# A change to a kernel

A Trainium2 kernel in raw Bass. Each change is traced through the code before it is run; then its result is given, and at the end why.

## The inputs

From the reference program:

~~~python
D_MODEL = 1024
BATCH = 1
SEQ = 128
DEPTH = 4
DEC_BATCH = 1
DEC_SEQ = 512
PAST_LEN = 128
GRID_W = 64
N_MIXERS = 3
N_ATTN_LAYERS = (DEPTH + 2) // 3
N_RWKV_LAYERS = (DEPTH + 1) // 3
N_POOL_LAYERS = DEPTH // 3
MLA_HEADS = 16
Q_LORA_RANK = 384
KV_LORA_RANK = 256
QK_NOPE_DIM = 64
QK_ROPE_DIM = 32
V_HEAD_DIM = 64
ROPE_THETA = 10000.0
Q_BLOCK = 128
RWKV_HEAD = 64
RWKV_HEADS = D_MODEL // RWKV_HEAD
DECAY_LORA = 64
AAA_LORA = 64
GATE_LORA = 128
RWKV_GN_EPS = 64e-5
POOL_WINDOWS = (2, 4, 8, 16)
POOL_GROUP = D_MODEL // len(POOL_WINDOWS)
D_FF = -(-8 * D_MODEL // (3 * 256)) * 256
ALPHA = (2 * DEPTH) ** 0.25
BETA = (8 * DEPTH) ** -0.25
LN_EPS = 1e-5
RMS_EPS = 1e-6
kernel_name = 'hybrid_mla_rwkv7_pool_diffusion_step'
~~~

The reference program's inputs, by name, type and shape:

~~~text
x_prompt: float32 [1, 128, 1024]
x_sample: float32 [1, 512, 1024]
cache_ckv: float32 [1, 2, 128, 256]
cache_kpe: float32 [1, 2, 128, 32]
state_wkv: float32 [1, 1, 2, 16, 64, 64]
c: float32 [1, 1024]
c_ctx: float32 [1024]
ada_w: float32 [4, 1024, 6144]
ada_b: float32 [4, 6144]
ln_g: float32 [4, 2, 1024]
ln_b: float32 [4, 2, 1024]
ffn_wg: float32 [4, 1024, 2816]
ffn_wu: float32 [4, 1024, 2816]
ffn_wd: float32 [4, 2816, 1024]
mla_wq_a: float32 [2, 1024, 384]
mla_q_norm: float32 [2, 384]
mla_wq_b: float32 [2, 384, 1536]
mla_wkv_a: float32 [2, 1024, 288]
mla_kv_norm: float32 [2, 256]
mla_wkv_b: float32 [2, 256, 2048]
mla_wo: float32 [2, 1024, 1024]
rwkv_mu: float32 [1, 6, 1024]
rwkv_wr: float32 [1, 1024, 1024]
rwkv_wk: float32 [1, 1024, 1024]
rwkv_wv: float32 [1, 1024, 1024]
rwkv_w0: float32 [1, 2, 1024]
rwkv_w1: float32 [1, 2, 1024, 64]
rwkv_w2: float32 [1, 2, 64, 1024]
rwkv_a0: float32 [1, 2, 1024]
rwkv_a1: float32 [1, 2, 1024, 64]
rwkv_a2: float32 [1, 2, 64, 1024]
rwkv_g1: float32 [1, 1024, 128]
rwkv_g2: float32 [1, 128, 1024]
rwkv_k_k: float32 [1, 1024]
rwkv_k_a: float32 [1, 1024]
rwkv_r_k: float32 [1, 16, 64]
rwkv_lnx_g: float32 [1, 1024]
rwkv_lnx_b: float32 [1, 1024]
rwkv_wo: float32 [1, 1024, 1024]
pool_w: float32 [1, 4, 256, 256]
pool_scale: float32 [1, 1024]
~~~

## The kernel

This version passes the check below. Parts that the changes do not touch are left out, as marked.

~~~python
from collections import namedtuple
from contextlib import ExitStack
import numpy as np
import concourse.bass as bass
from concourse import mybir
F32 = mybir.dt.float32
F32R = mybir.dt.float32r
U32 = mybir.dt.uint32
ALU = mybir.AluOpType
ACT = mybir.ActivationFunctionType
AX = mybir.AxisListType
P = 128
D = 1024
KD = D // P
TS, TP = 512, 128
T = TS + TP
HT = T // 2
DEPTH = 4
PAST = 128
GRID_W = 64
HEADS = 16
QR, KVR = 384, 256
NOPE, ROPE, VD = 64, 32, 64
FF = 2816
NF = FF // P
# ... lines 26 to 34 left out
CH = 8
RAW, RS = 3, 4
MIXER = [i % 3 for i in range(DEPTH)]
# ... lines 38 to 54 stand in the diff
CK = 64
NC = T // CK
# ... lines 57 to 67 left out
C_MLA_IN, C_MLA_V, C_MLA_HEADS, C_OUT = 6, 2, HEADS // 2, KD
C_RWKV_LORA, C_RWKV_UP, C_RWKV_RKV = 3, 5, 24
C_POOL = 2
HEADS_AT = C_MLA_IN + C_MLA_V
HEADS_AHEAD = 2
# ... lines 73 to 75 left out
LAYER_BASE = [0]
for _l in range(DEPTH):
    LAYER_BASE.append(LAYER_BASE[-1] + C_MIX[MIXER[_l]] + C_FFN)
NCHUNK = LAYER_BASE[-1]
# ... lines 80 to 100 left out
def unit_source(L, h):
    owed = OWED if L == 0 else 0
# ... lines 103 to 120 left out
MLA_IN = (3, 4, 5, 0, 1, 2)
# ... lines 122 to 167 left out
        self.tile, self.loop, self.owed = 0, None, False
# ... lines 169 to 187 left out
def build(nc, a, o):
    ctx = ExitStack()
    with ctx:
# ... lines 191 to 199 left out
        mods = [sb(f"mod{i}", [P, 48, 2]) for i in range(2)]
# ... lines 201 to 203 left out
        sc_c = sb("silu_c", [P, KD, 2])
# ... lines 205 to 208 left out
        ps = ctx.enter_context(nc.psum_tensor("ps", [P, 8, 512], F32))
# ... lines 210 to 212 left out
        pick = sb("pick", [P, 32])
        lnp = C("lnp").rearrange("p (l s g k) -> p l s g k", l=DEPTH, s=2, g=2)
        adab = C("adab").rearrange("p (l n) -> p l n", l=DEPTH)
# ... lines 216 to 222 left out
        w_land = [sem(f"w_land{i}") for i in range(RAW)]
        w_split = sem("w_split")
        w_hi_done = sem("w_hi_done")
        w_used = sem("w_used")
        w_part = [sem(f"w_part{i}") for i in range(RAW)]
        chain_dve, chain_act, chain_pool = sem("chain_dve"), sem("chain_act"), sem("chain_pool")
        stage_end = sem("stage_end")
        s_init, s_const, s_x = sem("s_init"), sem("s_const"), sem("s_x")
        ada_land = [sem(f"ada_land{i}") for i in range(ADA_SLOTS)]
        unit_land = [sem(f"unit_land{i}") for i in range(2)]
        unit_used, unit_red, unit_sum = sem("unit_used"), sem("unit_red"), sem("unit_sum")
# ... lines 234 to 237 left out
        def scope(fill):
            m = M()
            with ExitStack() as st:
                fill(m, lambda n, s, dt=F32: sb(n, s, dt, st))
            return m
        def f_ada(m, g):
# ... lines 244 to 254 stand in the diff
                m.acc = g(f"f_acc{L}", [P, 2, 512])
            return f
        def f_ln(t):
            def f(m, g):
                g(f"ln_gap{t}", [P, (KD if t % 2 else 2 * KD) * T])
                m.X, m.S = g(f"ln_X{t}", [P, 3, T]), g(f"ln_S{t}", [P, 5, T])
                m.diag = [m.X[:, n, :] for n in range(2)]
            return f
        def f_mla(L):
            def f(m, g):
# ... lines 265 to 282 left out
                m.diag = g(f"m_diag{L}", [P, BLOCKS, P])
                m.neg = g(f"m_neg{L}", [P, 2])
# ... lines 285 to 290 stand in the diff
            m.hset = [(g(f"r_hhi{i}", [P, KD, T], F32R), g(f"r_hlo{i}", [P, KD, T], F32R)) for i in range(2)]
            m.t32 = g("r_t32", [P, 2, T])
# ... lines 293 to 295 left out
        def f_rwb(m, g):
# ... lines 297 to 300 left out
            flat = lambda t: t.rearrange("p a t -> p (a t)").rearrange("p (c a t) -> p c a t", c=NC, a=2)
# ... lines 302 to 348 left out
        def f_pool(m, g):
            m.hhi, m.hlo = g("p_hhi", [P, KD, T], F32R), g("p_hlo", [P, KD, T], F32R)
            m.t32 = g("p_t32", [P, 2, T])
# ... lines 352 to 354 left out
            m.b = g("p_b", [P, 2, T + 64])
            m.cnt = g("p_cnt", [P, 4, T])
# ... lines 357 to 363 stand in the diff
        m_rwa, m_rwc, m_pool = scope(f_rwa), scope(f_rwc), scope(f_pool)
        r_d = nc.dram_tensor("r_scratch", (KD, P, T), F32, kind="Internal").ap()
# ... lines 366 to 386 left out
        q_mla = dict(zip(m_mla, uses("mla", dict(
# ... lines 388 to 404 left out
        def _(sp):
# ... lines 406 to 411 left out
            def stream(first, last):
                n = first
                while n < last:
                    loops = (last - n) // RAW
                    if n >= RAW and n % RAW == 0 and loops > 1:
                        with sp.Fori(0, loops) as i:
                            for u in range(RAW):
                                chunk(u, n, a["w"][i * RAW + (n + u)], i * RAW + (n + u - RAW + 1))
                        n += loops * RAW
                    else:
                        chunk(n % RAW, n, a["w"][n], n - RAW + 1 if n >= RAW else None)
                        n += 1
            def pieces(first, order, n0=0, n1=None):
                for n, runs in enumerate(order[n0:n1], first + n0):
                    if n >= RAW:
                        sp.wait_ge(w_split, n - RAW + 1)
                    k = 0
                    for c, k0, count in runs:
                        sp.dma_start(raw[:, n % RAW, k * P:(k + count) * P], a["w"][first + c][:, k0 * P:(k0 + count) * P]
                                     ).then_inc(w_part[n % RAW] if k else w_land[n % RAW], 16)
                        k += count
            def heads(L):
# ... lines 434 to 450 left out
                def values(j):
# ... lines 452 to 457 left out
                    for h in range(2):
                        n0 = j * P + 64 * h
                        sp.dma_start(m.v[b][HALF[h], :, :], v_d.rearrange("c (f t) n -> t (c f) n", f=2)[:, :, n0:n0 + CK]).then_inc(q.ldv, 16)
# ... lines 461 to 485 left out
                def inverses_in(j):
# ... lines 487 to 489 left out
                    if j >= 1:
                        sp.wait_ge(q.emptied, FILL["X", j - 1])
# ... lines 492 to 508 left out
                sp.dma_start(m.low[0:4 * UNITS, :, :],
                             a["pmask"][0:B, 1, 0:B].unsqueeze(0).to_broadcast([4 * UNITS, B, B])).then_inc(q.const, 16)
                pieces(first, order, len(order) - 1)
                for i in spans():
# ... lines 513 to 537 left out
                    if i == -2:
                        receptances(1)
                        stream(first + len(order), first + len(order) + RAW)
                    if 0 <= i + 1 < PAIRS:
# ... lines 542 to 562 stand in the diff
                else:
                    stream(LAYER_BASE[L], LAYER_BASE[L + 1])
        @block.gpsimd
        def _(pool):
            def split(raw_slot, slot, land, used, n1):
# ... lines 568 to 571 left out
                pool.wait_ge(w_hi_done, n1)
# ... lines 573 to 577 left out
            def stream(first, last):
                for n in range(first, last):
                    split(n % RAW, n % RS, 16 * (n // RAW + 1), n - RS + 1 if n >= RS else None, n + 1)
            def heads():
# ... lines 582 to 623 left out
                def centre(j):
                    pool.wait_ge(q.tmu, j + 1)
                    tt(m.ys[:, :, :], m.ys[:, :, :], m.mu[:, :].unsqueeze(2).to_broadcast(CC), ALU.subtract).then_inc(q.cen, 1)
# ... lines 627 to 654 left out
                tt(v[:, :, :], v[:, :, :], m.bon[FINAL % 4][:, :].unsqueeze(2).to_broadcast(CC), ALU.mult).then_inc(q.vb, 1)
            def attention(L):
                m, q = m_mla[L], q_mla[L]
                chunk = LAYER_BASE[L] + HEADS_AT + HEADS_AHEAD
# ... lines 659 to 662 left out
                def diagonal(j, u):
                    pool.wait_ge(q.rec, q.at.rec + 5 * j + u // 2 + 1)
                    if j:
# ... lines 666 to 671 stand in the diff
                    for u in range(BLOCKS):
                        diagonal(j, u)
                lo_part(HEADS // 2 - 1)
            mixed = MIXER.index(1)
            heads_at = LAYER_BASE[mixed] + C_RWKV_LORA + C_RWKV_UP + C_RWKV_RKV
            stream(0, HEADS_AT + HEADS_AHEAD)
            attention(0)
            stream(HEADS_AT + HEADS_AHEAD + HEADS // 2, LAYER_BASE[mixed])
            landed, order = [0] * RAW, rwkv_chunks()
            def rwkv_pieces(n0, n1):
                for n, runs in enumerate(order[n0:n1], LAYER_BASE[mixed] + n0):
                    if len(runs) > 1:
                        landed[n % RAW] += 16 * (len(runs) - 1)
                        pool.wait_ge(w_part[n % RAW], landed[n % RAW])
# ... lines 686 to 698 left out
        def _(pe):
# ... lines 700 to 702 left out
            def panel(KT, hi, lo, b, ready=None, between=None):
                for kt in range(KT):
# ... lines 705 to 710 left out
                    for w, r in ((wh, hi(kt)), (wl, hi(kt)), (wh, lo(kt))):
                        for h in range(2):
                            last = mm(ps[:, 2 * b + h, 0:HT], w, r[:, h * HT:(h + 1) * HT],
# ... lines 714 to 717 left out
            def ada():
                m = m_ada
                def turned_rows(cb):
# ... lines 721 to 727 stand in the diff
                        unit = 2 * cb + kh
                        pe.wait_ge(ada_lo, unit + 1)
                        hi, lo = m.hi[unit % ADA_SPLITS], m.lo[unit % ADA_SPLITS]
                        for n, r in enumerate((hi, lo)):
                            for k in range(4):
                                last = mm(ps[0:4, 4 + cb % 2, :], sc_hl[:, 4 * kh + k, :], r[:, k, :],
                                          start=kh == 0 and n == 0 and k == 0, stop=kh == 1 and n == 1 and k == 3)
# ... lines 735 to 742 stand in the diff
                chunks = [W.next(CH) for _ in pairs]
                ends = []
                both, last_pass = [(p, n) for p in range(len(pairs)) for n in range(2)], [(p, 2) for p in range(len(pairs))]
                for kt in range(KT):
# ... lines 747 to 750 left out
                    for p, n in both + last_pass if kt == 0 else [(p, n) for p in range(len(pairs)) for n in range(3)]:
# ... lines 752 to 755 left out
                        for h in range(2):
                            last = mm(ps[:, 2 * b + h, 0:HT], w, r[:, h * HT:(h + 1) * HT],
                                      start=kt == 0 and n == 0, stop=kt == KT - 1 and n == 2)
                            W.first(last)
                            if p and kt == KD - 1 and n == 0 and h == 0:
                                last.then_inc(w_used, 1)
                        if n == 2:
                            ends.append(last)
                return ends[-len(pairs):]
            def selected(sums, n):
                part = sums.rearrange("p (c d t r) -> p c t d r", c=n, d=2, r=4)
                for r in range(4):
                    last = mm(ps[32 * r:32 * r + 32, 2, HT:HT + 8 * n], pick[:, :], part[:, :, :, :, r], start=True, stop=True)
                return last
            def unit_sums(L):
                pe.wait_ge(unit_red, RED_BASE[L] + UNITS_OF[L] // 2)
                selected(m_ffn[L].part, ADA_UNITS // 2).then_inc(unit_sum, 1)
            def shift_sums(t, upd, at):
                q = q_ln[t]
                pe.wait_ge(upd, at + 1)
                for h in range(2):
                    last = mm(ps[:, 6 + h, 0:HT], ones, x[:, 0, h * HT:(h + 1) * HT], start=True, stop=True)
# ... lines 778 to 783 left out
            def totals(t, upd, at):
                m, q = m_ln[t], q_ln[t]
                pe.wait_ge(q.sh, q.at.sh + KD - 2)
                pe.wait_ge(q.acc, q.at.acc + 1)
                turned(t, m.S[:, 0, :], 2)
                pe.wait_ge(q.acc, q.at.acc + 2)
                turned(t, m.S[:, 1, :], 3)
                pe.wait_ge(upd, at + KD)
# ... lines 792 to 799 left out
            def spread(t):
                m, q = m_ln[t], q_ln[t]
                for n in range(2):
                    pe.wait_ge(q.diag, q.at.diag + n + 1)
                    for h in range(2):
                        last = mm(ps[:, 6 - 2 * n + h, 0:HT], ones, m.diag[n][:, h * HT:(h + 1) * HT], start=True, stop=True)
                    last.then_inc(q.bc, 1)
                if t < 2 * DEPTH - 1:
                    run_on(0)
            def ffn(L):
                m, q = m_ffn[L], q_ffn[L]
                f0, dn = 0, 0
# ... lines 812 to 817 stand in the diff
                            pe.wait_ge(q.act, q.at.act + f - 1)
                        hi, lo = lambda k: m.hhi[:, k, :], lambda k: m.hlo[:, k, :]
# ... lines 820 to 824 left out
                    f0 += nf
                    pe.wait_ge(q.act, q.at.act + f0 - 1)
                    pairs = 4 if f0 < NF else 3
                    for c in range(KD):
                        if c == 1:
                            pe.wait_ge(q.act, q.at.act + f0)
                        if c >= pairs:
                            pe.wait_ge(q.upd, q.at.upd + dn - pairs + 1)
                        if f0 == NF and L + 1 < DEPTH and c == 4:
                            unit_sums(L)
                        panel(nf, lambda k: m.ahi[:, k, :], lambda k: m.alo[:, k, :], c % pairs,
                              None if c else (q.lo, q.at.lo + f0 - nf)).then_inc(q.down, 1)
                        dn += 1
                        if f0 == NF and c == 1:
                            shift_sums(2 * L + 1, q.upd, q.at.upd + KD)
                totals(2 * L + 1, q.upd, q.at.upd + KD)
# ... lines 841 to 843 left out
            def out_proj(L, hhi, hlo, ready=None, between=None):
                q = q_out[L]
                for c in range(KD):
                    if c >= 3:
                        pe.wait_ge(q.upd, q.at.upd + c - 2)
                    panel(KD, lambda k: hhi[:, k, :], lambda k: hlo[:, k, :], c % 3, None if c else ready, None if c else between).then_inc(q.mm, 1)
                    if c == 1:
                        shift_sums(2 * L, q.upd, q.at.upd)
                totals(2 * L, q.upd, q.at.upd)
                spread(2 * L)
            def mla(L):
                m, q = m_mla[L], q_mla[L]
                if L:
                    for last in twins(KD, lambda k: m.hhi[:, k, :], lambda k: m.hlo[:, k, :], (0, 1), splits(q_split[2 * L]), (q_split[2 * L].hi, q_split[2 * L].at.hi)):
                        last.then_inc(q.in_mm, 1)
                for p in range(2 if L else 0, 4):
                    panel(KD, lambda k: m.hhi[:, k, :], lambda k: m.hlo[:, k, :], p,
                          None if p else splits(q_split[2 * L])).then_inc(q.in_mm, 1)
                def squares_of(sq, KT, b):
# ... lines 863 to 865 left out
                    last.then_inc(q.sums, 1)
# ... lines 867 to 872 left out
                for p in range(4, 6):
                    b = 2 * p - 7
                    pe.wait_ge(q.in_ev, q.at.in_ev + p - 2)
                    panel(KD, lambda k: m.hhi[:, k, :], lambda k: m.hlo[:, k, :], b).then_inc(q.in_mm, 1)
# ... lines 877 to 974 left out
                for j in range(HEADS // 2):
# ... lines 976 to 987 left out
                        scores(j + 1, 0)
                        queries(j + 1, 1)
# ... lines 990 to 995 stand in the diff
                out_proj(L, m.hhi, m.hlo, None, outputs)
            def rwkv(L):
# ... lines 998 to 1122 left out
                def solve(j, s):
                    g = 10 * j + s
                    if s == 0:
                        pe.wait_ge(q.emptied, FILL["X", j])
# ... lines 1127 to 1178 left out
                def corner(j, name):
                    X, A = m.XF[j % 2], m.stage[j % 2]
# ... lines 1181 to 1329 left out
            def pooling(L):
                m, q, (lo, at) = m_pool, q_out[L], splits(q_split[2 * L])
                for c in range(KD):
                    if c >= 3:
                        pe.wait_ge(q.upd, q.at.upd + c - 2)
# ... lines 1335 to 1344 left out
            for L in range(DEPTH):
# ... lines 1346 to 1350 left out
        def _(act):
            end = Ends(act)
            ch = Chain(act, chain_act)
# ... lines 1354 to 1361 stand in the diff
                        nc.scalar.copy(m.hi[u % ADA_SPLITS][:, :, :], m.ring[u % ADA_SLOTS][:, :, :]).then_inc(ada_hi, 1)
                    if u >= 4 and u % 2 == 0:
                        cb = u // 2 - 2
                        act.wait_ge(ada_mm, 2 * cb + 2)
                        nc.scalar.copy(m.rows[0:4, cb * 512:(cb + 1) * 512], ps[0:4, 4 + cb % 2, :]).then_inc(ada_row, 1)
                act.wait_ge(s_x, 16)
                end()
                end()
            def load_unit(L, h):
                if h >= 2:
                    act.wait_ge(unit_used, USED_BASE[L] + h - 1)
# ... lines 1373 to 1376 left out
            def split_h(t, src, col, t32, hhi, ready=None):
                q = q_split[t]
                for kt in range(KD + 1):
                    if kt >= 1:
                        act.wait_ge(q.val, q.at.val + kt)
                        nc.scalar.copy(hhi[:, kt - 1, :], t32[:, (kt - 1) % 2, :]).then_inc(q.hi, 1)
# ... lines 1383 to 1391 left out
            def squares(t, upd, at):
                m, q = m_ln[t], q_ln[t]
                af(warm, eps[:, 3:4], ACT.Sqrt, bias=eps[:, 3:4])
                for c in range(KD):
                    if c < 2:
                        act.wait_ge(q.d, q.at.d + c + 1)
                    else:
                        act.wait_ge(upd, at + c + 1)
                    if c in (4, 5):
                        nc.scalar.copy(m.X[:, c - 3, :], x[:, c, :]).then_inc(q.cp, 1)
# ... lines 1402 to 1408 left out
            def ffn(L):
# ... lines 1410 to 1420 left out
                f0 = 0
# ... lines 1422 to 1437 left out
            def mla(L):
# ... lines 1439 to 1450 left out
                for kt in range(2):
                    act.wait_ge(q.in_mm, q.at.in_mm + kt + 1)
# ... lines 1453 to 1456 left out
                act.wait_ge(q.in_mm, q.at.in_mm + 4)
                nc.scalar.copy(halves(m.q32[:, 0, :]), pair(3)).then_inc(q.in_ev, 1)
                act.wait_ge(q.sums, q.at.sums + 1)
# ... lines 1460 to 1465 left out
                act.wait_ge(q.cd, q.at.cd + 2)
# ... lines 1467 to 1470 left out
                for kt in range(1, 3):
                    act.wait_ge(q.in_mm, q.at.in_mm + kt + 4)
# ... lines 1473 to 1481 left out
                act.wait_ge(q.sums, q.at.sums + 2)
# ... lines 1483 to 1485 left out
                act.wait_ge(q.cd, q.at.cd + 3)
# ... lines 1487 to 1508 left out
                def hi_part(j, n):
                    t0, t1 = ((0, TS), (TS, T))[n]
                    act.wait_ge(q.oev, q.at.oev + 2 * j + n + 1)
# ... lines 1512 to 1517 stand in the diff
                    if j:
                        hi_part(j - 1, 1)
# ... lines 1520 to 1526 left out
            def rwkv(L):
                m, q = m_rwa, q_rwa
                l = q_ln[2 * L - 1]
                def hi_tile(idx, kt):
                    act.wait_ge(q.val, KD * idx + kt + 1)
                    nc.scalar.copy(m.hset[HSET[idx]][0][:, kt, :], m.t32[:, kt % 2, :]).then_inc(q.hi, 1)
# ... lines 1533 to 1851 left out
            def pooling(L):
# ... lines 1853 to 1865 left out
                def hi_part(kt):
                    act.wait_ge(qq.val, qq.at.val + kt + 1)
                    nc.scalar.copy(m.hhi[:, kt, :], m.t32[:, kt % 2, :]).then_inc(qq.hi, 1)
# ... lines 1869 to 1879 left out
            nc.scalar.copy(sc_hi[:, :, :], sc_c[:, :, :]).then_inc(s_init, 1)
# ... lines 1881 to 1891 left out
        def _(dve):
            end = Ends(dve)
            ch = Chain(dve, chain_dve)
# ... lines 1895 to 1914 stand in the diff
                    last = tt(hmod[:, n, :, :], mod[:, 4 * KD:5 * KD, :], both(L, 0, n), ALU.mult)
                if L:
                    ts(lna[:, 1, :, :], lnp[:, L - 1, 1, :, :], ALPHA, None, ALU.mult)
                    for n in range(2):
                        last = tt(hmix[:, n, :, :], mod[:, KD:2 * KD, :], both(L - 1, 1, n), ALU.mult)
                ch(last)
                last = tt(hmod[:, 1, :, :], hmod[:, 1, :, :], mod[:, 3 * KD:4 * KD, :], ALU.add)
                if L:
                    last = tt(hmix[:, 1, :, :], hmix[:, 1, :, :], mod[:, 0:KD, :], ALU.add)
                ch(last)
# ... lines 1925 to 1930 stand in the diff
                    for cd in range(2):
                        by = sc_c[:, 4 * kh + k, cd:cd + 1]
                        if kh == 0 and k == 0:
                            last = ts(acc[:, cd, :], unit[:, k, :], by, None, ALU.mult)
                        else:
                            last = stt(acc[:, cd, :], unit[:, k, :], by, acc[:, cd, :], ALU.mult, ALU.add)
                    if k < 3:
                        ch(last)
                last.then_inc(unit_used, 1)
# ... lines 1940 to 1946 stand in the diff
                q = q_split[t]
                for kt in range(KD):
                    dve.wait_ge(q.hi, q.at.hi + kt + 1)
                    tt(hlo[:, kt, :], t32[:, kt % 2, :], hhi[:, kt, :].bitcast(F32), ALU.subtract).then_inc(q.lo, 1)
            def scale_x():
                for kt in range(KD):
                    last = ts(x[:, kt, :], x[:, kt, :], ALPHA, None, ALU.mult)
                ch(last)
            def gated(c, b, gate, done):
                for h, t0, t1, cd in PIECES:
# ... lines 1957 to 1966 left out
            def sums(t, c, upd, at):
                m, q = m_ln[t], q_ln[t]
                add = lambda out, src: nc.vector.tensor_reduce(out, src.rearrange("p c t -> p t c"), AX.X, ALU.add)
                if c == 1:
                    dve.wait_ge(q.ksum, q.at.ksum + 1)
                    dve.wait_ge(upd, at + 2)
                    for k in range(2):
                        shift(t, k).then_inc(q.d, 1)
                elif c == 3:
                    dve.wait_ge(q.d, q.at.d + 2)
                    dve.wait_ge(upd, at + 4)
                    add(m.X[:, 0, :], x[:, 0:4, :]).then_inc(q.red, 1)
# ... lines 1979 to 1981 left out
                elif c == 5:
                    dve.wait_ge(q.red, q.at.red + 2)
                    dve.wait_ge(q.cp, q.at.cp + 2)
                    add(m.S[:, 0, :], m.X[:, :, :]).then_inc(q.red, 1)
                    dve.wait_ge(q.sq, q.at.sq + 6)
                    add(m.S[:, 1, :], m.S[:, 2:5, :]).then_inc(q.red, 1)
                elif c == 6:
                    dve.wait_ge(q.red, q.at.red + 4)
                    dve.wait_ge(upd, at + 7)
                    tt(m.S[:, 0, :], m.S[:, 0, :], x[:, 6, :], ALU.add).then_inc(q.acc, 1)
                    dve.wait_ge(q.sq, q.at.sq + 7)
                    tt(m.S[:, 1, :], m.S[:, 1, :], m.S[:, 2, :], ALU.add).then_inc(q.acc, 1)
            def scales(t):
# ... lines 1995 to 1999 left out
                def diagonal(n, c):
                    tt(m.diag[n].rearrange("p (j t) -> p j t", j=NCH), ident.unsqueeze(1).to_broadcast([P, NCH, P]),
                       cols[:, c, :].unsqueeze(2).to_broadcast([P, NCH, P]), ALU.mult).then_inc(q.diag, 1)
# ... lines 2003 to 2032 left out
            def norm_and_split(t, t32, hhi, hlo, affine=True):
                qs = q_split[t + 1]
                def lo(kt):
                    dve.wait_ge(qs.hi, qs.at.hi + kt + 1)
                    tt(hlo[:, kt, :], t32[:, kt % 2, :], hhi[:, kt, :].bitcast(F32), ALU.subtract).then_inc(qs.lo, 1)
# ... lines 2038 to 2048 left out
            def ffn(L):
                m, q = m_ffn[L], q_ffn[L]
                norm_and_split(2 * L, m.t32, m.hhi, m.hlo, False)
                gate = mods[L % 2][:, 5 * KD:6 * KD, :]
                ahead = L + 1 < DEPTH
                f0, dn = 0, 0
                for nf in FHALF:
                    for u in range(nf):
                        f, b = f0 + u, u % 2
                        dve.wait_ge(q.sil, q.at.sil + f + 1)
                        tt(halves(m.a32[:, f % 2, :]), halves(m.sil[:, f % 2, :]), pair(2 * b + 1), ALU.mult).then_inc(q.act, 1)
                        dve.wait_ge(q.hi, q.at.hi + f + 1)
# ... lines 2061 to 2066 stand in the diff
                            unit_step(L, h)
                    for c in range(KD):
                        if f0 == NF and c >= 2:
# ... lines 2070 to 2076 stand in the diff
                        gated(c, c % (4 if f0 < NF else 3), gate, q.upd)
                        if f0 == NF:
                            sums(2 * L + 1, c, q.upd, q.at.upd + KD)
                        dn += 1
                        if ahead and c in (UNITS_DOWN, UNITS_END)[f0 == NF][L]:
                            unit_step(L, (UNITS_DOWN, UNITS_END)[f0 == NF][L][c])
                        if ahead and f0 == NF and c == 5:
                            modulation(L + 1)
                    dve.wait_ge(q.upd, q.at.upd + dn)
            def out_proj(L, gate):
# ... lines 2087 to 2095 left out
                dve.wait_ge(q.upd, q.at.upd + KD)
            def mla(L):
# ... lines 2098 to 2106 left out
                dve.wait_ge(q.in_mm, q.at.in_mm + 3)
# ... lines 2108 to 2110 left out
                for kt in range(2):
                    c = m.c32[:, kt, PAST:KEYS]
                    stt(c, c, kvn[:, kt:kt + 1], m.rs[:, 1, :], ALU.mult, ALU.mult).then_inc(q.cd, 1)
# ... lines 2114 to 2121 left out
                last.then_inc(q.cd, 1)
# ... lines 2123 to 2138 left out
                def maximum(j, u):
                    g, b = BLOCKS * j + u, 2 * (u % 2)
                    dve.wait_ge(q.sc, q.at.sc + g + 1)
                    s, over = (ps[:, b:b + 2, 0:HT], AX.XY) if u < 8 else (ps[:, b, 0:P], AX.X)
                    ch(nc.vector.tensor_reduce(m.mx[:, u % 2:u % 2 + 1], s, over, ALU.max))
                    ts(m.neg[:, u % 2:u % 2 + 1], m.mx[:, u % 2:u % 2 + 1], -SM_SCALE, None, ALU.mult).then_inc(q.nmax, 1)
                def turned(j, u):
                    g = 5 * j + u // 2
                    dve.wait_ge(q.tr, q.at.tr + BLOCKS * j + u + 1)
                    if g >= 2:
# ... lines 2149 to 2154 stand in the diff
                for j in range(HEADS // 2):
                    expanded(j)
# ... lines 2157 to 2164 left out
                    for u in range(8):
                        turned(j, u)
# ... lines 2167 to 2176 stand in the diff
                def neighbours(kt):
                    dve.wait_ge(q.st, kt + 1)
                    h, xx = x[:, kt, :], m.xx[:, kt, :]
                    cp(xx[:, 0:T:T - 1], h[:, 1:T - 1:T - 3])
                    cp(xx[:, TS - 1:TS + 1], h[:, TS - 2:TS + 2:3])
# ... lines 2182 to 2186 left out
                def lo_part(n):
# ... lines 2188 to 2190 left out
                    tt(lo[:, kt, :], m.t32[:, kt % 2, :], hi[:, kt, :].bitcast(F32), ALU.subtract).then_inc(q.lo, 1)
# ... lines 2192 to 2221 left out
                flat = lambda t: t.rearrange("p c t -> p (c t)")
                dve.wait_ge(q_rwa.mm, DOWNS)
                ts(m.cols[:, :], rwp[:, :, 5], -1.0, 1.0, ALU.mult, ALU.add).then_inc(q.ready, 1)
# ... lines 2225 to 2243 left out
                def scan(j):
# ... lines 2245 to 2247 left out
                    for d in range(2):
                        nc.vector.tensor_tensor_scan(flat(m.PS[:, d, :, :]), flat(m.keep[:, :, :]), flat(m.LW[:, d, :, :]), 0.0, ALU.mult, ALU.add).then_inc(q.scan, 1)
                def norms(j):
# ... lines 2251 to 2253 left out
                    cp(m.nkk[:, :].rearrange("p (a n) -> p a n", n=64), m.nrm[:, :].unsqueeze(2).to_broadcast([P, 2 * NCH, 64])).then_inc(q.spr, 1)
# ... lines 2255 to 2268 left out
                def mean(j):
                    dve.wait_ge(q.tsum, j + 1)
                    ch(nc.vector.tensor_reduce(m.mu[:, :], m.ys[:, :, :], AX.X, ALU.add))
                    ts(m.mu[:, :], m.mu[:, :], 1.0 / 64, None, ALU.mult).then_inc(q.tmu, 1)
                def variance(j):
                    dve.wait_ge(q.tsq, j + 1)
                    nc.vector.tensor_reduce(m.var[:, :], m.y2[:, :, :], AX.X, ALU.add).then_inc(q.tvar, 1)
# ... lines 2276 to 2278 left out
                def gated_output(j, n):
# ... lines 2280 to 2286 left out
                    tt(z[:, t], ps[:, bank, 0:HT], m.gate[:, t], ALU.mult).then_inc(q.emptied, 1)
# ... lines 2288 to 2290 left out
                def final_norm(j):
# ... lines 2292 to 2301 left out
                    nc.vector.tensor_reduce(m.var[:, :], y2, AX.X, ALU.add).then_inc(q.tvar, 1)
# ... lines 2303 to 2323 left out
                def inverse_end(j):
                    cp(m.T[N], m.Z)
                    cp(m.L[j % 2][N], m.Z.rearrange("p i c -> p c i")).then_inc(q.inv, 1)
# ... lines 2327 to 2434 left out
            def pooling(L):
# ... lines 2436 to 2438 left out
                def lo_part(kt):
                    dve.wait_ge(qq.hi, qq.at.hi + kt + 1)
                    tt(m.hlo[:, kt, :], m.t32[:, kt % 2, :], m.hhi[:, kt, :].bitcast(F32), ALU.subtract).then_inc(qq.lo, 1)
                def body(kt):
# ... lines 2443 to 2453 left out
                    t32 = m.t32[:, kt % 2, :]
# ... lines 2455 to 2556 left out
def weight_tiles(w):
# ... lines 2558 to 2564 left out
    for L in range(DEPTH):
# ... lines 2566 to 2610 left out
        f0 = 0
# ... lines 2612 to 2622 left out
def kernel(**inputs):
# ... lines 2624 to 2629 left out
    stream = np.empty((NCHUNK, P, CH, P), np.float32)
# ... lines 2631 to 2672 left out
~~~

## The check

Each version is built for the chip and then run in the instruction-level simulator with its race detector on. The run must end, and the outputs must be finite and agree with the reference within bounds. A version can fail by a data race, a semaphore race, a deadlock, NaN or inf, wrong values, a read of memory that it has not written, or a refusal by the build. The simulator fills memory that was never written with NaN and refuses most reads of bytes that still belong to an earlier tile.

## Change 1, to the kernel above

~~~diff
--- before.py
+++ after.py
@@ -38,17 +38,22 @@
 ADA_SLOTS, ADA_SPLITS = 4, 3
 ADA_UNITS = 24
 UNIT = 4 * 512
-OWED = 0
-LATE_STEPS = ADA_LATE = 0
-UNITS_OF = [ADA_UNITS] * (DEPTH - 1)
+ADA_FIRST = 8
+ADA_LATE = 6
+LATE_STEPS = KD * ADA_LATE
+LATE_BUFFERS = 3
+LATE_PAIR = 7
+OWED = 4
+UNITS_OF = [ADA_UNITS + OWED] + [ADA_UNITS] * (DEPTH - 2)
 UNIT_BASE = [sum(UNITS_OF[:_l]) for _l in range(DEPTH - 1)]
 USED_BASE = [LATE_STEPS + _n for _n in UNIT_BASE]
 RED_BASE = [ADA_LATE + _n // 2 for _n in UNIT_BASE]
 _UP = {**{_f: (_f,) for _f in range(10)}, **{_f: (_f + 2,) for _f in range(12, 20)}}
-UNITS_UP = [_UP] * (DEPTH - 1)
-UNITS_TURN = [(10, 11)] * (DEPTH - 1)
-UNITS_DOWN = [{1: 12, 4: 13}] * (DEPTH - 1)
-UNITS_END = [{0: 22, 1: 23}] * (DEPTH - 1)
+_UP0 = {**{_f: (_f,) for _f in range(4)}, 4: (4, 5), 5: (6,), 6: (7,), 7: (8, 9), 8: (10,), 9: (11,), **{_f: (_f + 6,) for _f in range(12, 20)}}
+UNITS_UP = [_UP0] + [_UP] * (DEPTH - 2)
+UNITS_TURN = [(12, 13)] + [(10, 11)] * (DEPTH - 2)
+UNITS_DOWN = [{2: 14, 3: 15, 5: 16, 6: 17}] + [{1: 12, 4: 13}] * (DEPTH - 2)
+UNITS_END = [{0: 26, 1: 27}] + [{0: 22, 1: 23}] * (DEPTH - 2)
 FFN_WORDS = (2 * KD + 2 * FHALF[0] + 6) * T
 RUN_ON = 6
 LEVELS = 6
@@ -244,11 +249,17 @@
             m.rows = g("ada_rows", [4, 6 * D])
             m.hi, m.lo = ([g(f"ada_{n}{i}", [P, 4, 512], F32R) for i in range(ADA_SPLITS)] for n in ("hi", "lo"))
             m.ring = [g(f"ada_ring{i}", [P, 4, 512]) for i in range(ADA_SLOTS)]
+        def f_late(m, g):
+            g("late_gap0", [P, 6 * T])
+            m.acc = [g("late_acc0", [P, 2, 512])]
+            g("late_gap1", [P, 2 * T - 1024 + 6 * T])
+            m.step = [g(f"late_step{i}", [P, 512]) for i in range(LATE_BUFFERS)]
+            m.acc.append(g("late_acc1", [P, 2, 512]))
         def f_ffn(L):
             def f(m, g):
                 m.hhi, m.hlo = g(f"f_hhi{L}", [P, KD, T], F32R), g(f"f_hlo{L}", [P, KD, T], F32R)
                 m.t32 = g(f"f_t32{L}", [P, 2, T])
-                m.part = m.t32[:, 0, 0:ADA_UNITS // 2 * 32]
+                m.part, m.owed = m.t32[:, 0, 0:ADA_UNITS // 2 * 32], m.t32[:, 1, 0:OWED // 2 * 32]
                 m.sil, m.a32 = g(f"f_sil{L}", [P, 2, T]), g(f"f_a32{L}", [P, 2, T])
                 m.ahi, m.alo = g(f"f_ahi{L}", [P, FHALF[0], T], F32R), g(f"f_alo{L}", [P, FHALF[0], T], F32R)
                 m.unit = [g(f"f_unit{L}{i}", [P, 4, 512]) for i in range(2)]
@@ -285,6 +296,7 @@
                 m.total = g(f"m_total{L}", [P, BLOCKS])
                 m.rc = g(f"m_rc{L}", [P, BLOCKS])
                 m.mx = g(f"m_mx{L}", [P, 2])
+                m.part = g(f"m_part{L}", [P, 32 * ADA_LATE]) if L == 0 else None
             return f
         def f_rwa(m, g):
             m.hid = {k: (g(f"r_{k}hi", [P, T], F32R), g(f"r_{k}lo", [P, T], F32R)) for k in "wag"}
@@ -357,7 +369,7 @@
         m_rwb = scope(f_rwb)
         whi = sb("w_hi", [P, RS, CH * P], F32R)
         wlo = sb("w_lo", [P, RS, CH * P], F32R)
-        m_ada = scope(f_ada)
+        m_ada, m_late = scope(f_ada), scope(f_late)
         m_ffn = [scope(f_ffn(L)) for L in range(DEPTH)]
         m_ln = [scope(f_ln(t)) for t in range(2 * DEPTH)]
         m_mla = {L: scope(f_mla(L)) for L in range(DEPTH) if MIXER[L] == 0}
@@ -542,21 +554,41 @@
                         inverses_out(i + 1)
                         inverses_in(i + 1)
             src = a["ada_w"][0].rearrange("(k p) n -> p k n", p=P)
-            for u in range(ADA_UNITS):
+            for u in range(ADA_FIRST):
                 slot = u % ADA_SLOTS
-                if u == ADA_SLOTS:
-                    sp.dma_start(x[:, :, :], a["x"].rearrange("k p t -> p k t")).then_inc(s_x, 16)
                 if u >= ADA_SLOTS:
                     sp.wait_ge(ada_lo, u - ADA_SLOTS + 1)
                 sp.dma_start(m_ada.ring[slot][:, :, :],
                              src[:, 4 * (u % 2):4 * (u % 2) + 4, (u // 2) * 512:(u // 2 + 1) * 512]
                              ).then_inc(ada_land[slot], 16)
+            pieces(0, [[(c, 0, CH)] for c in MLA_IN], 0, 1)
+            sp.dma_start(x[:, :, :], a["x"].rearrange("k p t -> p k t")).then_inc(s_x, 16)
+            def late_step(s):
+                c, k = divmod(s, KD)
+                if s == 0:
+                    sp.wait_ge(q_mla[0].in_mm, q_mla[0].at.in_mm + C_MLA_IN)
+                if s >= LATE_BUFFERS:
+                    sp.wait_ge(unit_used, s - LATE_BUFFERS + 1)
+                cb = c + ADA_FIRST // 2
+                sp.dma_start(m_late.step[s % LATE_BUFFERS][:, :], a["ada_w"][0][k * P:(k + 1) * P, cb * 512:(cb + 1) * 512]
+                             ).then_inc(ada_land[s % LATE_BUFFERS], 16)
             for L in range(DEPTH):
                 if MIXER[L] == 1:
                     held = LAYER_BASE[L] + C_RWKV_LORA + C_RWKV_UP + C_RWKV_RKV + RAW
                     pieces(LAYER_BASE[L], rwkv_chunks(), 0, -2)
                     heads(L)
                     stream(held, LAYER_BASE[L + 1])
+                elif L == 0:
+                    pieces(0, [[(c, 0, CH)] for c in MLA_IN], 1)
+                    n = HEADS_AT + HEADS_AHEAD + RAW
+                    stream(C_MLA_IN, n)
+                    for s in range(LATE_BUFFERS):
+                        late_step(s)
+                    for j in range(LATE_PAIR):
+                        stream(n + j, n + j + 1)
+                        for s in range(LATE_PAIR * j + LATE_BUFFERS, min(LATE_PAIR * (j + 1) + LATE_BUFFERS, LATE_STEPS)):
+                            late_step(s)
+                    stream(n + LATE_PAIR, LAYER_BASE[1])
                 elif MIXER[L] == 0:
                     pieces(LAYER_BASE[L], [[(c, 0, CH)] for c in MLA_IN])
                     stream(LAYER_BASE[L] + C_MLA_IN, LAYER_BASE[L + 1])
@@ -666,6 +698,8 @@
                         pool.wait_ge(q.av, q.at.av + 5 * j - (1 if u < 8 else 0))
                     nc.gpsimd.tensor_tensor(m.diag[:, u, :], ident, m.rc[:, u:u + 1].to_broadcast([P, P]), ALU.mult).then_inc(q.diag, 1)
                 for j in range(HEADS // 2):
+                    if L == 0 and j == LATE_PAIR:
+                        pool.wait_ge(unit_used, LATE_STEPS)
                     if j:
                         lo_part(j - 1)
                     stream(chunk + j, chunk + j + 1)
@@ -721,7 +755,7 @@
                     pe.wait_ge(ada_row, cb + 1)
                     for n in range(4 * cb, 4 * cb + 4):
                         mm(ps[:, 6, 2 * n:2 * n + 2], m.rows[0:4, n * P:(n + 1) * P], fold, start=True, stop=True)
-                for cb in range(12):
+                for cb in range(ADA_FIRST // 2):
                     if cb >= 2:
                         pe.wait_ge(ada_row, cb - 1)
                     for kh in range(2):
@@ -735,8 +769,8 @@
                         last.then_inc(ada_mm, 1)
                     if cb >= 2:
                         turned_rows(cb - 2)
-                turned_rows(10)
-                turned_rows(11)
+                turned_rows(ADA_FIRST // 2 - 2)
+                turned_rows(ADA_FIRST // 2 - 1)
                 end()
                 end()
             def twins(KT, hi, lo, pairs, ready, highs):
@@ -812,6 +846,9 @@
                 for nf in FHALF:
                     for u in range(nf):
                         f = f0 + u
+                        if L == 0 and f == 8:
+                            pe.wait_ge(unit_red, ADA_LATE + OWED // 2)
+                            selected(m.owed, OWED // 2).then_inc(unit_sum, 1)
                         if f0 and u < 2:
                             pe.wait_ge(q.upd, q.at.upd + (dn if u else dn - 2))
                         if f >= 2:
@@ -990,6 +1027,9 @@
                     weighted(j, 4)
                     if ahead:
                         scores(j + 1, 1)
+                if L == 0:
+                    pe.wait_ge(unit_red, ADA_LATE)
+                    selected(m.part[:, :], ADA_LATE).then_inc(unit_sum, 1)
                 def outputs(kt):
                     if kt in (0, HEADS // 2 - 1):
                         pe.wait_ge(q.olo, q.at.olo + 2 * (kt + 1 if kt else HEADS // 2 - 1))
@@ -1354,8 +1394,8 @@
             af = nc.scalar.activation
             def ada():
                 m = m_ada
-                for u in range(ADA_UNITS + 3):
-                    if u < ADA_UNITS:
+                for u in range(ADA_FIRST + 3):
+                    if u < ADA_FIRST:
                         act.wait_ge(ada_land[u % ADA_SLOTS], 16 * (u // ADA_SLOTS + 1))
                         if u >= ADA_SPLITS:
                             act.wait_ge(ada_mm, u - ADA_SPLITS + 1)
@@ -1512,6 +1552,8 @@
                     nc.scalar.copy(m.hhi[:, j, t0:t1], m.O[:, t0:t1]).then_inc(q.ohi, 1)
                 for j in range(HEADS // 2):
                     expanded(j)
+                    if L == 0 and j == 7:
+                        act.wait_ge(unit_red, ADA_LATE - 1)
                     if j:
                         hi_part(j - 1, 0)
                     exponential(j, 0)
@@ -1895,20 +1937,24 @@
             tt, ts, stt, cp = nc.vector.tensor_tensor, nc.vector.tensor_scalar, nc.vector.scalar_tensor_tensor, nc.vector.tensor_copy
             def ada():
                 m = m_ada
-                for u in range(ADA_UNITS):
+                for u in range(ADA_FIRST):
                     dve.wait_ge(ada_hi, u + 1)
                     tt(m.lo[u % ADA_SPLITS][:, :, :], m.ring[u % ADA_SLOTS][:, :, :], m.hi[u % ADA_SPLITS][:, :, :].bitcast(F32),
                        ALU.subtract).then_inc(ada_lo, 1)
                 end()
-                ch(cp(mods[0][:, :, :], ps[:, 6, 0:96].rearrange("p (n c) -> p n c", c=2)))
-                modulation(0)
+                ch(cp(mods[0][:, 0:16, :], ps[:, 6, 0:32].rearrange("p (n c) -> p n c", c=2)))
+                shifted(0, 0, 16)
                 end()
-            def modulation(L):
+            def shifted(L, n0, n1):
                 mod = mods[L % 2]
-                ch(tt(mod[:, :, :], mod[:, :, :], adab[:, L, :].unsqueeze(2).to_broadcast([P, 48, 2]), ALU.add))
+                ch(tt(mod[:, n0:n1, :], mod[:, n0:n1, :], adab[:, L, n0:n1].unsqueeze(2).to_broadcast([P, n1 - n0, 2]), ALU.add))
                 for part in (1, 4):
-                    s = mod[:, part * KD:(part + 1) * KD, :]
-                    ch(ts(s, s, 1.0, None, ALU.add))
+                    if n0 <= part * KD < n1:
+                        s = mod[:, part * KD:(part + 1) * KD, :]
+                        ch(ts(s, s, 1.0, None, ALU.add))
+            def modulation(L, n0=0, n1=6 * KD):
+                mod = mods[L % 2]
+                shifted(L, n0, n1)
                 both = lambda l, s, n: lnp[:, l, s, n, :].unsqueeze(2).to_broadcast([P, KD, 2])
                 ts(lna[:, 0, :, :], lnp[:, L, 0, :, :], ALPHA, None, ALU.mult)
                 for n in range(2):
@@ -1925,6 +1971,7 @@
             def unit_step(L, h):
                 m = m_ffn[L]
                 c, kh = divmod(h, 2)
+                owed = OWED if L == 0 else 0
                 dve.wait_ge(unit_land[h % 2], 16 * (UNIT_BASE[L] // 2 + h // 2 + 1))
                 acc, unit = m.acc, m.unit[h % 2]
                 for k in range(4):
@@ -1940,7 +1987,7 @@
                 dve.wait_ge(unit_used, USED_BASE[L] + h + 1)
                 if kh:
                     flat = acc.rearrange("p d n -> p (d n)")
-                    out = m.part[:, 32 * c:32 * c + 32]
+                    out = m.owed[:, 32 * c:32 * c + 32] if h < owed else m.part[:, 32 * c - 16 * owed:32 * c - 16 * owed + 32]
                     nc.vector.tensor_reduce(out, flat.rearrange("p (b x) -> p b x", x=32), AX.X, ALU.add, apply_transpose=True).then_inc(unit_red, 1)
                     dve.wait_ge(unit_red, RED_BASE[L] + c + 1)
             def split_lo(t, t32, hhi, hlo):
@@ -2061,6 +2108,10 @@
                         tt(m.alo[:, u, :], m.a32[:, f % 2, :], m.ahi[:, u, :].bitcast(F32), ALU.subtract).then_inc(q.lo, 1)
                         for h in UNITS_UP[L].get(f, ()) if ahead else ():
                             unit_step(L, h)
+                        if L == 0 and f == 9:
+                            dve.wait_ge(unit_sum, 2)
+                            ch(cp(mods[0][:, 40:48, :], ps[:, 2, HT:HT + 16].rearrange("p (t c) -> p t c", c=2)))
+                            shifted(0, 40, 48)
                     f0 += nf
                     if ahead and f0 < NF:
                         for h in UNITS_TURN[L]:
@@ -2070,7 +2121,7 @@
                             pre_shift(2 * L + 1, c)
                         dve.wait_ge(q.down, q.at.down + dn + 1)
                         if ahead and f0 == NF and c == 4:
-                            dve.wait_ge(unit_sum, L + 1)
+                            dve.wait_ge(unit_sum, L + 3)
                             ch(cp(mods[(L + 1) % 2][:, :, :], ps[:, 2, HT:HT + 96].rearrange("p (t c) -> p t c", c=2)))
                         if f0 < NF:
                             dve.wait_ge(q.xa, q.at.xa + c + 1)
@@ -2149,6 +2200,23 @@
                         dve.wait_ge(q.av, q.at.av + g - 1)
                     b, n = (4, 512) if u < 8 else (5, P)
                     cp(m.pt[:, g % 2, u % 2, 0:n], ps[:, b, 0:n]).then_inc(q.ptd, 1)
+                def late_step(s):
+                    c, k = divmod(s, KD)
+                    dve.wait_ge(ada_land[s % LATE_BUFFERS], 16 * (ADA_FIRST // ADA_SLOTS + s // LATE_BUFFERS + 1))
+                    if k == 0 and c >= 2:
+                        dve.wait_ge(unit_red, c - 1)
+                    step, acc = m_late.step[s % LATE_BUFFERS], m_late.acc[c % 2]
+                    for cd in range(2):
+                        by = sc_c[:, k, cd:cd + 1]
+                        if k:
+                            last = nc.vector.scalar_tensor_tensor(acc[:, cd, :], step[:, :], by, acc[:, cd, :], ALU.mult, ALU.add)
+                        else:
+                            last = nc.vector.tensor_scalar(acc[:, cd, :], step[:, :], by, None, ALU.mult)
+                    last.then_inc(unit_used, 1)
+                    dve.wait_ge(unit_used, s + 1)
+                def late_total(c):
+                    flat = m_late.acc[c % 2].rearrange("p d n -> p (d n)").rearrange("p (b x) -> p b x", x=32)
+                    nc.vector.tensor_reduce(m.part[:, 32 * c:32 * c + 32], flat, AX.X, ALU.add, apply_transpose=True).then_inc(unit_red, 1)
                 def reciprocals(j, qt):
                     dve.wait_ge(q.pexp, q.at.pexp + BLOCKS * j + 2 * qt + 2)
                     nc.vector.reciprocal(m.rc[:, 2 * qt:2 * qt + 2], m.total[:, 2 * qt:2 * qt + 2]).then_inc(q.rec, 1)
@@ -2167,10 +2235,19 @@
                         maximum(j, u + 2)
                         if u % 2:
                             reciprocals(j, u // 2)
+                        s = LATE_PAIR * j + u
+                        if L == 0 and u < LATE_PAIR and s < LATE_STEPS:
+                            late_step(s)
+                            if s % KD == KD - 1:
+                                late_total(s // KD)
                     turned(j, 9)
                     reciprocals(j, 4)
                 output(HEADS // 2 - 1, 0)
                 output(HEADS // 2 - 1, 1)
+                if L == 0:
+                    dve.wait_ge(unit_sum, 1)
+                    ch(cp(mods[0][:, 16:40, :], ps[:, 2, HT:HT + 8 * ADA_LATE].rearrange("p (t c) -> p t c", c=2)))
+                    modulation(0, 16, 40)
                 out_proj(L, mods[L % 2][:, 2 * KD:3 * KD, :])
             def rwkv(L):
                 m, q = m_rwa, q_rwa
~~~

### Trace

1. The hunks in order.
 - Constants: `ADA_FIRST` 8, `ADA_LATE` 6, `LATE_STEPS` 48, `OWED` 4, with new unit tables and bases.
 - Scopes: `f_late` (2 accumulators, 3 step buffers), `m.owed` in `t32`, `m.part` in layer 0's attention scope.
 - SP: 8 early units, then 48 late loads on `ada_land[0..2]` interleaved with weight chunks.
 - Pool: a wait for `unit_used` 48 at pair 7.
 - PE: a shorter `ada`, and new `selected` calls into bank 2 at FFN f=8 and after the attention pairs.
 - ACT: a shorter `ada`, and a wait for `unit_red` 5 at pair 7.
 - DVE: partial `mods[0]` copies (0:16, 16:40, 40:48), `late_step`, `late_total`, `m.owed`, `unit_sum` L+3.

2. Is every modulation column produced? Eight early units are 4 blocks of 512 columns, so columns 0:16 of `mods`. Late blocks `cb = c + 4` run 4 to 9, so 16:40. Owed units 0..3 are blocks 10 and 11, so 40:48. `shifted` adds 1.0 to part 1 (8, inside 0:16) and part 4 (32, inside 16:40), each once. Coverage is complete.

3. Do the late step counts agree? DVE runs s = 7j+u for u<7: 0..6 at j=0, 21..27 at j=3, 42..47 at j=6. SP primes 0,1,2, then sends 3..9 at j=0, 24..30 at j=3 and 45..47 at j=6. That is 48 on both sides. Each early slot received two DMAs, so it holds 32, and `16 * (2 + s // 3 + 1)` gives 48 for s=0..2 and 64 for s=3. A reload of a slot waits for `unit_used` s-2, which is step s-3 finished, so one slot never has two loads in flight. The counts close.

4. Can SP and Pool lock DVE? SP's chunk 13+j waits for `w_split` 11+j, so chunk 10+j, which Pool splits at pair j after `lo_part(j - 1)`. Without that split DVE still has steps through 7j+2. The place of `output(j - 1, ...)` in DVE's pair loop is among the left-out lines, before the `u` loop or not shown. Nothing printed forms a cycle.

5. Are the late accumulators ordered? Each step waits for its own `unit_used` s+1, so the next read of `acc` follows a completed write. `late_total` follows that wait. Reuse of `acc` at c=2 waits for `unit_red` 1, the total of c=0. For c=4 the wait is 3, the total of c=2. This closes.

6. Does the overlay collide with attention tiles? The gaps of 6T put `acc0` over the tail of an 8T tile and the steps over the tail of the next, if `hhi` and `hlo` come first; that order is left out. SP starts after `in_mm` reaches 6, when all six input panels are done. `hi_part(6, 0)` waits for `unit_red` 5, the last use of `acc0` (c=4), and Pool's `lo_part(6)` waits for `unit_used` 48. The guards match that layout.

7. Do the FFN numbers agree? `_UP0` covers units 0..11 by f=9 and 18..25 at f=12..19; the turn takes 12 and 13, the down phase 14..17, the end 26 and 27. That is 28. For h=4, c=2, `m.part` starts at 64-64=0. `unit_sum` is 1 after attention, 2 after the owed sums and 3 at layer 0's end, which is L+3. These close.

8. Who else uses bank 2 around the new attention sums? `selected` writes `ps[32 * r:32 * r + 32, 2, HT:HT + 8 * n]` for n=6, columns 320..367 of bank 2 in all four quadrants. Earlier readers are the last scores' maximum and exponential. `weighted(7, 4)` consumes probabilities made from them, so those reads precede if its left-out body waits on `ptd`.

9. What follows on PE? `out_proj` runs panel c=0 into banks 0 and 1, then panel c=1 into `ps[:, 2 * b + h, 0:HT]`, banks 2 and 3. On DVE, `dve.wait_ge(unit_sum, 1)` is followed by `cp(mods[0][:, 16:40, :], ps[:, 2, HT:HT + 8 * ADA_LATE]...)`. Does anything make panel 1 wait for that copy? `if c >= 3` is the first wait on `upd`; `ready` is None. `outputs` waits for `olo` 14 and 16, which depend on DVE's `output(7, ...)`, issued before the copy and so saying nothing of it. The weight waits shown lead to Pool and ACT, and through them only to DVE work issued before the copy. The DVE read and PE write of bank 2 have no ordering in the printed lines.

10. Are disjoint columns enough? The Trainium skill's page on PSUM says a TensorE write against a VectorE read in one bank and quadrant collides even at disjoint columns, and that guarding goes by bank and quadrant. The older `unit_sums` differs: it comes after the wait on `upd`, DVE copies only after `q.down` of panel 4, and bank 2's next panel, c=7, waits for `upd`. The new copy has no such bracket.

11. At f=8 of the FFN the owed sums are issued before `pe.wait_ge(q.act, q.at.act + f - 1)`. PE's last such wait, at f=7, proved act through f=5. At f=6 DVE reads `pair(2 * b + 1)` with b=0, banks 2 and 3. The wait on `unit_red` 8 is met by unit 3 at f=3. So the write into bank 2 is not ordered after DVE's f=6 read.

12. The copy after f=9 has the same gap. PE at f=10 waits for act 9, which DVE gave at f=8, then writes banks 0..3, if f=10 lies in the first half as the unit tables suggest. DVE's copy of bank 2 comes after act 10. Nothing shown orders these two.

13. Weighing: counts, coverage, slots and overlay guards hold as far as shown. Bank 2 is left unordered between PE and DVE in attention's tail and twice in the FFN. The attention one comes first: panel 1 against the copy of 16:40. Panel 0 is long, so the accesses may not overlap in time, and their columns differ; a bytewise detector might stay silent. By the bank rule the expected failure is a PSUM bank race.

Verdict before the run: it fails with a data race (chance of passing: 35 in 100).

### Result

The version failed with a data race.

~~~text
PsumBankConflict: PSUM bank conflict (core 0): PE WRITE(ps) and the earlier DVE READ(ps) both use PSUM bank 2, partitions 0-31, and nothing orders them: the earlier instruction is DVE instruction #467 and engine PE is only synchronized with DVE instructions through #466.
Prior Instruction I-35952 : DVE TensorCopy wait:S[unit_sum]>=1 out=[dt.float32@mod0_set+32:[[96, 128], [1, 48]]] in=[dt.float32@ps_set+1344:[[4096, 128], [1, 48]]]  update:S[chain_dve]++1
Current Instruction I-6103 :  PE Matmult wait:S[w_split]>=18 out=[dt.float32@ps_set+1024:[[4096, 128], [1, 320]]] in=[dt.float32r@m_hhi0_set:[[5120, 128], [1, 320]], dt.float32r@w_hi_set+1024:[[4096, 128], [1, 128]]] start_tensor_calc=True stop_tensor_calc=False tile_size=(128, 128) tile_position=(0, 0)  update:S[w_used]++1
~~~

## Trying a fix

Step 9 found it: DVE #467 is the `unit_sum` >= 1 copy of bank 2, PE is synchronized only through #466, and the matmul is output panel 1. PE needs a DVE count raised after the copy; `q.upd` supplies one. Steps 11 and 12's FFN gaps are mended too.

~~~diff
--- before.py
+++ after.py
@@ -847,11 +847,11 @@
                     for u in range(nf):
                         f = f0 + u
-                        if L == 0 and f == 8:
-                            pe.wait_ge(unit_red, ADA_LATE + OWED // 2)
-                            selected(m.owed, OWED // 2).then_inc(unit_sum, 1)
                         if f0 and u < 2:
                             pe.wait_ge(q.upd, q.at.upd + (dn if u else dn - 2))
                         if f >= 2:
                             pe.wait_ge(q.act, q.at.act + f - 1)
+                        if L == 0 and f == 8:
+                            pe.wait_ge(unit_red, ADA_LATE + OWED // 2)
+                            selected(m.owed, OWED // 2).then_inc(unit_sum, 1)
                         hi, lo = lambda k: m.hhi[:, k, :], lambda k: m.hlo[:, k, :]
                         if f == 0:
@@ -884,4 +884,6 @@
                     if c >= 3:
                         pe.wait_ge(q.upd, q.at.upd + c - 2)
+                    if L == 0 and c == 1:
+                        pe.wait_ge(q.upd, q.at.upd + 1)
                     panel(KD, lambda k: hhi[:, k, :], lambda k: hlo[:, k, :], c % 3, None if c else ready, None if c else between).then_inc(q.mm, 1)
                     if c == 1:
@@ -2104,4 +2106,8 @@
                         f, b = f0 + u, u % 2
                         dve.wait_ge(q.sil, q.at.sil + f + 1)
+                        if L == 0 and f == 8:
+                            dve.wait_ge(unit_sum, 2)
+                            ch(cp(mods[0][:, 40:48, :], ps[:, 2, HT:HT + 16].rearrange("p (t c) -> p t c", c=2)))
+                            shifted(0, 40, 48)
                         tt(halves(m.a32[:, f % 2, :]), halves(m.sil[:, f % 2, :]), pair(2 * b + 1), ALU.mult).then_inc(q.act, 1)
                         dve.wait_ge(q.hi, q.at.hi + f + 1)
@@ -2109,8 +2115,4 @@
                         for h in UNITS_UP[L].get(f, ()) if ahead else ():
                             unit_step(L, h)
-                        if L == 0 and f == 9:
-                            dve.wait_ge(unit_sum, 2)
-                            ch(cp(mods[0][:, 40:48, :], ps[:, 2, HT:HT + 16].rearrange("p (t c) -> p t c", c=2)))
-                            shifted(0, 40, 48)
                     f0 += nf
                     if ahead and f0 < NF:
~~~

Panel 1 now follows the copy through the first `q.upd`. In the FFN, act 7 precedes the owed sums, and their copy, behind the f=8 `sil` wait, precedes act 9, which PE awaits at f=10. No count changes. The risks are a left-out dependence of the first output update on panel 1, which would deadlock, a `sil` count that does not cover both panels, and a later fault hidden by the early stop. The existing wait pattern makes the first two unlikely. Chance of passing: 83 in 100.

The patched version passed the check.

The run confirms that the four edits together pass; it was not made on a chip. The patch cures the race, but with more order than the copy needs: panel 1 also waits for the first output update, so their overlap is given up. That this update needs nothing of panel 1, and that `sil` covers both FFN panels, were guesses at left-out lines. The attention wait was not tested without the FFN hunks, so neither gap is proven.

## Why change 1 failed

The deciding rule, stated by the Trainium skill's PSUM page, is that accesses of two engines are kept apart by bank and quadrant; disjoint columns do not help. Before the change the only such sums shown, `unit_sums`, were bracketed by `q.down` and `upd`. On a chip, overlap would raise a collision and could corrupt the read. Whether the two meet in time was not run.

The trace in hindsight. Step 9 decided it and step 10 gave the right rule.

Step 9 is false in "`if c >= 3` is the first wait on `upd`": `shift_sums` waits for `at + 1` right after panel 1, too late to help. It is also loose on `olo`: by the counts only 16 rests on `output(7, ...)`, while 14 rests on pair 6's output; both come before the copy, so its conclusion stands. Step 6 is false in "the steps over the tail of the next": three steps are 1536 words and 2T is 1280, so the third runs 256 words past that tail and `acc1` lies beyond. Steps 4, 6 and 8 rested on left-out lines.

The result settles step 13's doubt that a bytewise detector "might stay silent". The failing run stopped before the FFN places of steps 11 and 12. The patched version orders both, so no run shows whether either would have been reported.

To carry over. When a small PSUM result is parked in unused columns of a shared bank, check that every later matmul into that bank, in a quadrant that the copy reads and at any columns, either spares the parked columns and is waited for by the reader's copy, as panel 4 is in the older `unit_sums`, or itself waits for that copy or for a compute instruction or drain that the same engine issued after it. Check too that the sums themselves wait for the bank's earlier readers.
